# A change to a kernel

A Trainium2 kernel in raw Bass. Each change is traced through the code before it is run; then its result is given, and at the end why.

## The inputs

From the reference program:

~~~python
D_MODEL = 1024
BATCH = 1
SEQ = 512
DEPTH = 2
N_BRANCH = 4
BRANCH_WIDTH = D_MODEL // 2
POOL_WINDOWS = (2, 4, 8, 16)
POOL_GROUPS = len(POOL_WINDOWS)
POOL_GROUP_DIM = BRANCH_WIDTH // POOL_GROUPS
HGRN_HEAD_DIM = 128
HGRN_HEADS = BRANCH_WIDTH // HGRN_HEAD_DIM
HGRN_CHUNK = 64
GMLP_CHUNK = 128
GMLP_GROUPS = 4
GMLP_GROUP_DIM = BRANCH_WIDTH // GMLP_GROUPS
FOX_HEAD_DIM = 128
FOX_HEADS = BRANCH_WIDTH // FOX_HEAD_DIM
FOX_BLOCK = 128
N_IN = BRANCH_WIDTH * (1 + 4 + 2 + 3) + FOX_HEADS
PEER_HEADS = 8
PEER_N_KEYS = 128
PEER_N_EXPERTS = PEER_N_KEYS * PEER_N_KEYS
PEER_TOPK = 16
PEER_QUERY_DIM = 256
PEER_HALF = PEER_QUERY_DIM // 2
PEER_BLOCK = 128
ALPHA = (2.0 * DEPTH) ** 0.25
BETA = (8.0 * DEPTH) ** -0.25
LN_EPS = 1e-5
RMS_EPS = 1e-6
NEG_BIG = -1e30
kernel_name = "hybrid_pool_hgrn2_gmlp_fox_peer_deepnorm"
_drawn_inputs = setup_inputs
def setup_inputs(seed: int = 0) -> dict:
    key = jax.random.key(seed)
    ks = jax.random.split(key, 24)
    f32 = jnp.float32
    L, D, W = DEPTH, D_MODEL, BRANCH_WIDTH
    def nrm(k, shape, scale):
        return jax.random.normal(k, shape, f32) * scale
    return {
        "x": nrm(ks[0], (BATCH, SEQ, D), 1.0),
        "w_in": nrm(ks[1], (L, D, N_IN), D ** -0.5),
        "b_fox_f": nrm(ks[2], (L, FOX_HEADS), 0.1),
        "pool_w": nrm(ks[3], (L, POOL_GROUPS, POOL_GROUP_DIM, POOL_GROUP_DIM), POOL_GROUP_DIM ** -0.5),
        "pool_scale": 1.0 + nrm(ks[4], (L, W), 0.02),
        "hgrn_lb_logits": nrm(ks[5], (L, W), 0.1),
        "hgrn_norm_g": 1.0 + nrm(ks[6], (L, HGRN_HEAD_DIM), 0.02),
        "gmlp_ln_g": 1.0 + nrm(ks[7], (L, W), 0.02),
        "gmlp_ln_b": nrm(ks[8], (L, W), 0.02),
        "gmlp_ws": nrm(ks[9], (L, GMLP_GROUPS, GMLP_CHUNK, GMLP_CHUNK), 0.02),
        "gmlp_bs": 1.0 + nrm(ks[10], (L, GMLP_GROUPS, GMLP_CHUNK), 0.01),
        "w_gate": nrm(ks[11], (L, D, N_BRANCH * D), D ** -0.5),
        "b_gate": nrm(ks[12], (L, N_BRANCH * D), 0.02),
        "w_branch": nrm(ks[13], (L, N_BRANCH, W, D), BETA * W ** -0.5),
        "w_out": nrm(ks[14], (L, D, D), BETA * D ** -0.5),
        "ln1_g": 1.0 + nrm(ks[15], (L, D), 0.02),
        "ln1_b": nrm(ks[16], (L, D), 0.02),
        "peer_wq": nrm(ks[17], (L, D, PEER_HEADS * PEER_QUERY_DIM), D ** -0.5),
        "peer_keys": nrm(ks[18], (L, 2, PEER_HEADS, PEER_N_KEYS, PEER_HALF), PEER_HALF ** -0.5),
        "peer_u": nrm(ks[19], (L, PEER_N_EXPERTS, D), D ** -0.5),
        "peer_v": nrm(ks[20], (L, PEER_N_EXPERTS, D), BETA),
        "ln2_g": 1.0 + nrm(ks[21], (L, D), 0.02),
        "ln2_b": nrm(ks[22], (L, D), 0.02),
    }
def setup_inputs(seed=0):
    import zlib
    import numpy as np
    out = dict(_drawn_inputs(seed))
    spreads = {}
    factors = {'b_fox_f': 3.092,
     'pool_scale': 3.573,
     'hgrn_lb_logits': 8.0,
     'hgrn_norm_g': 4.133,
     'gmlp_ln_g': 29.332,
     'gmlp_ln_b': 29.96,
     'gmlp_bs': 14.59,
     'b_gate': 4.354}
    for name, (base, spread) in spreads.items():
        noise = np.random.default_rng([zlib.crc32(name.encode()), seed]).standard_normal(out[name].shape)
        drawn = base * np.exp(spread * noise) if base else spread * noise
        out[name] = __import__('jax').numpy.asarray(drawn.astype(out[name].dtype))
    for name, factor in factors.items():
        out[name] = (out[name] * factor).astype(out[name].dtype)
    return out
~~~

## The kernel

This version passes the check below. Parts that the changes do not touch are left out, as marked.

~~~python
import math
from contextlib import ExitStack
import concourse.bass as bass
from concourse import mybir
F32 = mybir.dt.float32
F32R = mybir.dt.float32r
U32 = mybir.dt.uint32
U16 = mybir.dt.uint16
ALU = mybir.AluOpType
ACT = mybir.ActivationFunctionType
AX = mybir.AxisListType.X
ds = bass.ds
P = 128
D_MODEL = 1024
SEQ = 512
DEPTH = 2
KT = D_MODEL // P
NT = SEQ // P
W = D_MODEL // 2
WT = W // P
POOL_WINDOWS = (2, 4, 8, 16)
PEER_HEADS = 8
TOPK = 16
PAIRS = PEER_HEADS * TOPK
N_LISTS = 2 * PEER_HEADS
ALPHA = (2.0 * DEPTH) ** 0.25
LN_EPS = 1e-5
RMS_EPS = 1e-6
NEG_BIG = -1e30
LOWEST = -3.0e38
FOX_SCALE = float(P) ** -0.5
LEVELS = (64, 32, 16, 8)
DIAG = 8
EC = 4
NG = P // EC
FAR = P
TD = SEQ - FAR
DT = TD // P
TB = 32
NTB = TD // TB
AHEAD_ROUTE = 12
AHEAD_SPREAD = 3
# ... lines 43 to 50 stand in the diff
FAR_PER_GROUP = FAR_DOTS + (13,) * 6 + (4,) * 11 + (3,) * 2 + (0,) * 2
WIDE = 4
N_CAND = WIDE * TOPK + (TOPK - WIDE) * WIDE
T_POOL, T_HQ, T_GU, T_FQ, T_HF, T_FK = range(6)
N_HI, N_HG, N_GV, N_FV = range(4)
W_IN_ORDER = (0, 1, 5, 7, 2, 8, 3, 4, 6, 9)
def make_link(eng, sem, start=0):
    done = [0]
    def link(ins):
        done[0] += 1
        ins.then_inc(sem, 1)
        eng.wait_ge(sem, start + done[0])
    link.done = done
    return link
def as_f32(v):
    return v.bitcast(F32)
def matmul_split(nc, out, lhsT, rhs, first, last):
    (lh, ll), (rh, rl) = lhsT, rhs
    nc.tensor.matmul(out, lh, rl, start=first, stop=False)
    nc.tensor.matmul(out, lh, rh, start=False, stop=False)
    return nc.tensor.matmul(out, ll, rh, start=False, stop=last)
def matmul_high(nc, out, high, rhs, first):
    rh, rl = rhs
    nc.tensor.matmul(out, high, rl, start=first, stop=False)
    nc.tensor.matmul(out, high, rh, start=False, stop=False)
def build_program(nc, a):
    with ExitStack() as whole:
        class Signals:
            def __init__(self):
                self.named, self.held = {}, ExitStack()
            def __call__(self, name):
                if name not in self.named:
                    self.named[name] = self.held.enter_context(nc.semaphore(name))
                return self.named[name]
            def clear(self, pool):
                for signal in self.named.values():
                    pool.sem_clear(signal)
            def release(self):
                self.held.close()
        sem = Signals()
        layers_seen = {}
        def sb(ctx, name, shape, dt=F32, side="left"):
            n = layers_seen[name] = layers_seen.get(name, -1) + 1
# ... lines 94 to 234 left out
        def enter_stage(layer, projT, projN, w_ff, ffT, peer_before, load_next, first_block):
            n_T, n_N = 3, 2
            n_pairs = n_T + n_N
            with ExitStack() as ctx:
# ... lines 239 to 254 left out
                with nc.Block() as block:
                    @block.sync
                    def _(sp):
# ... lines 258 to 288 left out
                        with sp.Fori(0, n_T - 1) as i:
# ... lines 290 to 300 left out
                    def _(pe):
# ... lines 302 to 343 left out
                        with pe.Fori(1, n_T + 1) as j:
# ... lines 345 to 355 left out
                    def pairs_after_first(eng, split, copy, parity):
# ... lines 357 to 362 left out
                        with eng.Fori(1, n_T) as j:
# ... lines 364 to 374 left out
                    def _(act):
                        def copy(o, i):
                            return nc.scalar.activation(o, i, ACT.Copy)
                        def high(j, b):
                            if isinstance(j, int) and j == 1:
                                act.wait_ge(mm_done, 7 + b)
                            elif not isinstance(j, int) or j:
# ... lines 382 to 443 left out
        def query_stage(layer, merged, early, keys, mixed, qT, load_next, raw, wo_in):
            with ExitStack() as ctx:
# ... lines 446 to 451 left out
                rows = [keys[:, 8 * i:8 * i + 8, :].rearrange("p l n -> p (l n)") for i in range(2)]
# ... lines 453 to 631 left out
        for layer in range(DEPTH):
            with ExitStack() as upper:
# ... lines 634 to 670 left out
                with ExitStack() as ffn:
# ... lines 672 to 674 left out
                    with ExitStack() as ctx:
                        with ExitStack() as until_projected:
                            mixed = sb(until_projected, "mixed", [P, 2, KT, SEQ], F32R)
                        qT = sb(ctx, "qT", [P, 4, 4, SEQ])
                        keys = sb(ctx, "keys", [P, N_LISTS, P])
                        load_u = first_u("rt", NG_FULL)
                        def load_next(sp):
                            sp.dma_start(keys[:], a["peer_keys"][layer]).then_inc(peer("rt_keys_in"), 16)
                            for r in range(2):
                                load_u(sp, r)
                        query_stage(layer, merged, far.rows, keys, mixed, qT, load_next, w_raw, wo_in)
                        projecting.close()
                        uh = sb(kept, "u_high", [P, EC, KT, P], F32R, side="right")
                        ul = sb(kept, "u_low", [P, EC, KT, P], F32R, side="right")
                        u = (ur, uh, ul)
                        route_stage(nc, a, layer, sb, peer, bank, qT, keys, (xh, xl), u, first_u("sp", NG_FULL + AHEAD_ROUTE),
                                    ident, iota_row, rowT, colT, gateT, far)
                    storing = spread_stage(nc, a, layer, sb, peer, bank, (xh, xl), u, first_u("ex", 0), iota_row, rowT, colT, gateT)
                first_block = [merged[:].rearrange("p k n -> p (k n)"), *(v[:].rearrange("p c k n -> p (c k n)") for v in (uh, ul))]
                def closing_norm(ctx):
                    return Norm(ctx, "cl", first_block[0][:, 0:DT * D_MODEL].rearrange("p (t d) -> p t d", d=D_MODEL), None,
                                far.rows[:, 0, :], far.rows[:, 1, :])
                experts_stage(nc, a, layer, sb, peer, bank, xh, xl, u, far, storing, sem, closing_norm, first_block, project_sems())
        kept.close()
def merge_stage(nc, a, layer, sb, sem, bank, projT, xh, xl, spare, merged, wo_raw, wo_in, clear_entered):
    KW = KT + WT
    with ExitStack() as ctx:
        brh = sb(ctx, "brh", [P, 2, WT, SEQ], F32R)
        brl = sb(ctx, "brl", [P, 2, WT, SEQ], F32R)
        raw = sb(ctx, "mg_raw", [P, 2, KW, P])
        wh = sb(ctx, "mg_wh", [P, 2, KW, P], F32R)
        wl = sb(ctx, "mg_wl", [P, 2, KW, P], F32R)
        b_gate = sb(ctx, "b_gate", [P, KT, 4])
        gate = sb(ctx, "gate", [P, 2, SEQ])
        prod = sb(ctx, "prod", [P, 2, SEQ])
        loaded = [sem(f"mg_loaded{b}") for b in range(2)]
        logits_in = [sem(f"mg_logits_in{b}") for b in range(2)]
        full_in = [sem(f"mg_full_in{b}") for b in range(2)]
        bias_in = sem("mg_bias_in")
        br_high, br_low = sem("mg_br_high"), sem("mg_br_low")
        w_high = sem("mg_w_high")
        w_low = sem("mg_w_low")
        gate_mm = sem("mg_gate_mm")
        br_mm = sem("mg_br_mm")
        gated = sem("mg_gated")
# ... lines 720 to 726 stand in the diff
            with eng.Fori(0, KT // 2) as i:
                for b in range(2):
                    body(KT * m + 2 * i + b, 2 * i + b, b)
        first_full = projT[:, 4:6].rearrange("p j h t -> p j (h t)")[:, :, 0:KW * P].rearrange("p j (k n) -> p j k n", n=P)
        def raw_of(n, b):
            if isinstance(n, int) and n < 2:
                return spare[:].rearrange("p (b k n) -> p b k n", b=2, n=P)[:, n]
            if isinstance(n, int) and n in (GATES_AHEAD, GATES_AHEAD + 1):
                return first_full[:, b]
            return raw[:, b, needed(n)]
        def needed(n):
            return slice(KT if isinstance(n, int) and n < GATES_AHEAD else 0, KW)
        def round_of(n, b):
            if isinstance(n, int):
                return 16 * (n // 2) + 16 if n < GATES_AHEAD else 16 * (n // 2)
            return 8 * (n - b)
        with nc.Block() as block:
            @block.sync
            def _(sp):
                sp.dma_start(b_gate[:], a["b_gate"][layer]).then_inc(bias_in, 16)
                def load(n, m, dt, b):
                    sp.dma_start(raw[:, b, needed(n)], a["w_merge"][layer, m, dt, :, needed(n)]).then_inc(loaded[b], 16)
                def load_logits(n):
                    sp.dma_start(gate[:, n % 2, :], a["gate_logits"][n]).then_inc(logits_in[n % 2], 16)
                for n in range(2):
                    load_logits(n)
                for n in range(2, 4):
                    load(n, n // KT, n % KT, n % 2)
                for b in range(2):
                    n = GATES_AHEAD + b
                    sp.dma_start(first_full[:, b], a["w_merge"][layer, n // KT, n % KT]).then_inc(full_in[b], 16)
                for n in range(2, GATES_AHEAD):
                    sp.wait_ge(prods, n + 1)
                    load_logits(n)
# ... lines 761 to 773 stand in the diff
                            load(n, m, 2 * i + b, b)
            @block.gpsimd
            def _(pool):
                clear_entered(pool)
            @block.tensor
            def _(pe):
                pe.sem_inc(br_mm, 2)
                for m in range(4):
                    if m:
                        pe.wait_ge(br_low, WT + m)
                    def multiply(n, dt, b):
                        if isinstance(n, int) and n == 0:
                            pe.wait_ge(w_high, 1)
                            for k in range(WT):
                                pe.wait_ge(br_high, k + 1)
                                nc.tensor.matmul(bank[2][:], wh[:, 0, KT + k, :], brh[:, 0, k, :], start=k == 0, stop=False)
                            pe.wait_ge(w_low, 3)
                            for k in range(WT):
                                pe.wait_ge(br_low, k + 1)
                                nc.tensor.matmul(bank[2][:], wh[:, 0, KT + k, :], brl[:, 0, k, :], start=False, stop=False)
                                mm = nc.tensor.matmul(bank[2][:], wl[:, 0, KT + k, :], brh[:, 0, k, :], start=False, stop=k == WT - 1)
                            mm.then_inc(br_mm, 1)
                            return
                        if isinstance(n, int) and n == GATES_AHEAD:
                            pe.wait_ge(w_high, n + 1)
                            pe.wait_ge(gated, n + 1)
                            for k in range(KT):
                                matmul_high(nc, bank[b][:], wh[:, b, k, :], (xh[:, k, :], xl[:, k, :]), k == 0)
                            pe.wait_ge(w_low, n + 3)
                            for k in range(KT):
                                mm = nc.tensor.matmul(bank[b][:], wl[:, b, k, :], xh[:, k, :], start=False, stop=k == KT - 1)
                            mm.then_inc(gate_mm, 1)
                        else:
                            pe.wait_ge(w_low, n + 3)
                        if not isinstance(n, int) or n > GATES_AHEAD:
                            pe.wait_ge(gated, n + 1)
                            for k in range(KT):
                                mm = matmul_split(nc, bank[b][:], (wh[:, b, k, :], wl[:, b, k, :]), (xh[:, k, :], xl[:, k, :]),
                                                  k == 0, k == KT - 1)
                            mm.then_inc(gate_mm, 1)
                        pe.wait_ge(prods, n + 1)
                        for k in range(WT):
                            mm = matmul_split(nc, bank[2 + b][:], (wh[:, b, KT + k, :], wl[:, b, KT + k, :]),
                                              (brh[:, m % 2, k, :], brl[:, m % 2, k, :]), k == 0, k == WT - 1)
                        mm.then_inc(br_mm, 1)
                    units(pe, m, multiply)
            @block.scalar
            def _(act):
                act.sem_inc(gated, 2)
                def split_branch(m):
                    if m >= 2:
                        act.wait_ge(br_mm, KT * (m - 1) + 2)
                    parts = [slice(k, k + 1) for k in range(WT)] if m == 0 else [slice(0, WT)]
                    for part in parts:
                        nc.scalar.activation(brh[:, m % 2, part], projT[:, m, part], ACT.Copy).then_inc(br_high, 1)
                def high(n, b):
                    act.wait_ge(br_mm, n + 1)
                    if isinstance(n, int) and n in (GATES_AHEAD, GATES_AHEAD + 1):
                        act.wait_ge(full_in[b], 16)
                    else:
                        act.wait_ge(loaded[b], round_of(n, b))
                    nc.scalar.activation(wh[:, b, needed(n)], raw_of(n, b), ACT.Copy).then_inc(w_high, 1)
                high(0, 0)
                split_branch(0)
                high(1, 1)
                act.wait_ge(bias_in, 16)
                for m in range(4):
                    if m in (0, 2):
                        split_branch(m + 1)
                    def sigmoids(n, dt, b, last=False):
                        here = isinstance(n, int) and n < GATES_AHEAD
                        if here:
                            act.wait_ge(logits_in[b], round_of(n, b))
                        else:
                            act.wait_ge(gate_mm, n + 1 - GATES_AHEAD)
                            act.wait_ge(prods, n + 1)
# ... lines 850 to 856 stand in the diff
                    else:
                        with act.Fori(0, KT // 2 - 1) as i:
                            for b in range(2):
                                sigmoids(KT * m + 2 * i + b, 2 * i + b, b)
                        for b in range(2):
                            sigmoids(KT * m + KT - 2 + b, KT - 2 + b, b, last=True)
            @block.vector
            def _(dve):
                V = nc.vector
                dve.sem_inc(w_low, 2)
                dve.sem_inc(prods, 2)
                dve.sem_inc(added, 2)
                def split_branch(m):
                    if m:
                        dve.wait_ge(br_high, WT + m)
                        V.tensor_tensor(brl[:, m % 2], projT[:, m], as_f32(brh[:, m % 2]), ALU.subtract).then_inc(br_low, 1)
                        return
                    for k in range(WT):
                        dve.wait_ge(br_high, k + 1)
                        V.tensor_tensor(brl[:, 0, k], projT[:, 0, k], as_f32(brh[:, 0, k]), ALU.subtract).then_inc(br_low, 1)
                def low(n, b):
                    dve.wait_ge(w_high, n + 1)
                    V.tensor_tensor(wl[:, b, needed(n)], raw_of(n, b), as_f32(wh[:, b, needed(n)]),
                                    ALU.subtract).then_inc(w_low, 1)
                low(0, 0)
                split_branch(0)
                low(1, 1)
                for m in range(4):
                    if m in (0, 2):
                        split_branch(m + 1)
                    def products(n, dt, b, last=False):
                        dve.wait_ge(gated, n + 3)
                        dve.wait_ge(br_mm, n + 3)
                        dve.wait_ge(added, n + 1)
                        if m == 0:
                            V.tensor_tensor(merged[:, dt, :], gate[:, b, :], bank[2 + b][:], ALU.mult).then_inc(prods, 1)
                            V.engine_nop().then_inc(added, 1)
                        else:
                            V.tensor_tensor(prod[:, b, :], gate[:, b, :], bank[2 + b][:], ALU.mult).then_inc(prods, 1)
                            dve.wait_ge(prods, n + 3)
# ... lines 897 to 903 stand in the diff
                    else:
                        with dve.Fori(0, KT // 2 - 1) as i:
                            for b in range(2):
                                products(KT * m + 2 * i + b, 2 * i + b, b)
                        for b in range(2):
                            products(KT * m + KT - 2 + b, KT - 2 + b, b, last=True)
class HiddenAhead:
    def __init__(self, nc, a, layer, ctx, sb, sem, bank, x, u, load_next, stage, first, groups, next_stage):
        self.nc, self.a, self.layer, self.bank, self.x, self.first = nc, a, layer, bank, x, first
        self.ur, self.uh, self.ul = u
        self.load_next, self.groups = load_next, groups
        self.next_in, self.next_high, self.next_low, self.next_mm = (
            sem(f"{next_stage}_{n}") for n in ("u_in0", "u_high", "u_low", "h_mm"))
        self.hid = sb(ctx, f"ahead{first}_hid", [P, EC, TD])
        self.u_in = [sem(f"{stage}_u_in{r}") for r in range(2)]
        self.h_out = [sem(f"ah{first}_h_out{r}") for r in range(2)]
        self.u_high = sem(f"{stage}_u_high")
        self.u_low = sem(f"{stage}_u_low")
        self.h_mm = sem(f"{stage}_h_mm")
        self.h_act = sem(f"{stage}_h_act")
    def load(self, sp, n, r):
        H = EC // 2
        sp.wait_ge(self.u_low, EC * n + H * r + H)
        sp.dma_start(self.ur[:, H * r:H * r + H],
                     self.a["peer_u"][self.layer, NG_FULL + self.first + n, :, H * r:H * r + H]).then_inc(self.u_in[r], 16)
    def store(self, sp, n, r):
        H = EC // 2
        sp.wait_ge(self.h_act, EC * n + H * r + H + 4)
        sp.dma_start(self.a["hidden"][self.first + n, :, H * r:H * r + H], self.hid[:, H * r:H * r + H]).then_inc(self.h_out[r], 16)
    def load_for_next_stage(self, sp, groups, r):
        H = EC // 2
        sp.wait_ge(self.u_low, EC * groups + H * r + H)
        self.load_next(sp, r)
    def loads_and_stores(self, sp, groups):
        with sp.Fori(0, groups - 1) as n:
            for r in range(2):
                self.load(sp, n + 1, r)
            for r in range(2):
                self.store(sp, n, r)
        for r in range(2):
            self.load_for_next_stage(sp, groups, r)
        for r in range(2):
# ... lines 946 to 1025 left out
def route_stage(nc, a, layer, sb, sem, bank, qT, keys, x, u, load_next, ident, iota_row, rowT, colT, gateT, far):
    H, K = PEER_HEADS, TOPK
    with ExitStack() as ctx:
# ... lines 1029 to 1062 left out
        with nc.Block() as block:
# ... lines 1064 to 1079 left out
            def _(pe):
                def score(t):
                    for j in range(4):
                        pe.wait_ge(sc_ready, 4 * t + j + 1)
                        for q in range(4):
                            n = 4 * j + q
                            mm = nc.tensor.matmul(bank[j][:, q * P:(q + 1) * P], qT[:, n // 4, n % 4, t * P:(t + 1) * P],
                                                  keys[:, n, :], start=True, stop=True)
# ... lines 1088 to 1243 left out
def spread_stage(nc, a, layer, sb, sem, bank, x, u, load_next, iota_row, rowT, colT, gateT):
    STEP = 16
    with ExitStack() as ctx:
        ahead = HiddenAhead(nc, a, layer, ctx, sb, sem, bank, x, u, load_next, "sp", AHEAD_ROUTE, AHEAD_SPREAD, "ex")
# ... lines 1248 to 1262 left out
        assert STEPS == 2 * CHUNKS
# ... lines 1264 to 1368 left out
def experts_stage(nc, a, layer, sb, sem, bank, xh, xl, u, far, storing, projected, closing_norm, first_block, pj):
    V, A = nc.vector, nc.scalar.activation
    H = EC // 2
    with ExitStack() as ctx:
# ... lines 1373 to 1400 left out
        norm = closing_norm(ctx)
# ... lines 1402 to 1406 left out
        def groups(eng, start, stop, body):
            with eng.Fori(0, (stop - start) // 2) as i:
# ... lines 1409 to 1412 left out
        with nc.Block() as block:
            @block.sync
            def _(sp):
# ... lines 1416 to 1437 left out
                with sp.Fori(0, NG_FULL - 3) as n:
# ... lines 1439 to 1446 left out
                with sp.Fori(0, (NG_AHEAD - 2) // 2) as i:
# ... lines 1448 to 1538 left out
            def _(act):
# ... lines 1540 to 1544 left out
                def gelu(n, b, c):
                    act.wait_ge(h_mm, EC * n + c + 5)
                    if not isinstance(n, int) or n >= 2:
# ... lines 1548 to 1693 left out
def mixer_stage(nc, a, layer, sb, sem, mg_loaded, bank, x, spare, projT, projN, ffT, ident, lvl_mask, neg_mask, head_sel,
# ... lines 1695 to 1697 left out
    with ExitStack() as ctx:
# ... lines 1699 to 1732 left out
        params_in = {n: sem(f"mx_{n}_in") for n in ("poolw", "pools", "normg", "ws", "bs", "lng", "lnb", "bfox")}
# ... lines 1734 to 1751 left out
        after = ([(("level", i), 2) for i in range(NL + 1)] + [(("keys", 0), 1)] + [(("tile", t), 1) for t in range(NT)]
# ... lines 1753 to 1757 left out
        first_step[("end", 0)] = range(at, UNITS + 3)
# ... lines 1759 to 1761 left out
        def raw_gate(n):
            return gl_raw[:, n % 2] if 0 < n < GATES_EARLY else spare[:].rearrange("p (k n) -> p k n", n=P)
        def load_gate(sp, n):
            if n > GATES_EARLY:
# ... lines 1766 to 1777 left out
        def bank_of_gate(n):
            return bank[n % 2] if n < GATES_EARLY else bank[3]
        def multiply_gate(pe, n, start=0, stop=KT):
            if start == 0:
                if n >= GATES_EARLY:
                    pe.wait_ge(gl_ready, n)
                elif n >= 2:
                    pe.wait_ge(gl_ready, n - 1)
            if start == 0 and stop == KT:
                pe.wait_ge(gl_high, n + 1)
                for k_in in range(KT):
                    matmul_high(nc, bank_of_gate(n)[:], gl_wh[:, n % 2, k_in, :], (x[0][:, k_in, :], x[1][:, k_in, :]), k_in == 0)
                pe.wait_ge(gl_low, n + 1)
                for k_in in range(KT):
                    mm = nc.tensor.matmul(bank_of_gate(n)[:], gl_wl[:, n % 2, k_in, :], x[0][:, k_in, :], start=False, stop=k_in == KT - 1)
                mm.then_inc(gl_mm, 1)
                return
            if start == 0:
                pe.wait_ge(gl_low, n + 1)
            for k_in in range(start, stop):
                mm = matmul_split(nc, bank_of_gate(n)[:], (gl_wh[:, n % 2, k_in, :], gl_wl[:, n % 2, k_in, :]),
                                  (x[0][:, k_in, :], x[1][:, k_in, :]), k_in == 0, k_in == KT - 1)
            if stop == KT:
                mm.then_inc(gl_mm, 1)
        def keep_gate(act, n):
            act.wait_ge(gl_mm, n + 1)
            if n >= 2:
                act.wait_ge(gl_out[n % 2], 16 * (n // 2))
            nc.scalar.activation(gl_kept[:, n % 2, :], bank_of_gate(n)[:], ACT.Copy).then_inc(gl_ready, 1)
            if n + 2 < GATES_AHEAD:
                high_gate(act, n + 2)
        with nc.Block() as block:
            @block.sync
            def _(sp):
                load_gate(sp, 1)
                for name, dst, src in (
                        ("bfox", b_fox, a["b_fox_f"][layer]), ("poolw", pool_w, a["pool_w"][layer]),
# ... lines 1815 to 1818 left out
                    sp.dma_start(dst[:], src).then_inc(params_in[name], 16)
                sp.dma_start(bs_row[:].rearrange("p g t -> p (g t)"),
                             a["gmlp_bs"][layer].partition_broadcast(P)).then_inc(params_in["bs"], 16)
                for n in range(GATES_AHEAD - 2):
# ... lines 1823 to 1825 left out
                sp.wait_ge(gl_low, GATES_AHEAD)
# ... lines 1827 to 1829 left out
                for n in range(GATES_AHEAD - 2, GATES_AHEAD):
                    sp.wait_ge(gl_ready, n + 1)
                    sp.dma_start(a["gate_logits"][n], gl_kept[:, n % 2, :]).then_inc(gl_out[n % 2], 16)
                for b in range(2):
                    sp.wait_ge(gl_out[b], 16 * (GATES_AHEAD // 2))
            @block.gpsimd
            def _(pool):
                nc.gpsimd.memset(fones[:], 1.0).then_inc(fones_done, 1)
                low_gate(pool, 0)
                low_gate(pool, 1)
                pool.wait_ge(params_in["ws"], 16)
                nc.gpsimd.affine_select(out=ws[:], in_=ws[:], compare_op=ALU.is_ge, fill=0.0, base=0,
                                        pattern=[[0, WT], [1, P]], channel_multiplier=-1).then_inc(ws_masked, 1)
                for n in range(2, GATES_AHEAD):
                    low_gate(pool, n)
            @block.tensor
            def _(pe):
                def logits(n):
                    h, t = divmod(n, NT)
                    cols = (t + 1) * P
                    b = bank[4 + n % 2]
                    if n >= 2:
                        pe.wait_ge(fx_exp, n - 1)
                    nc.tensor.matmul(b[:, 0:cols], fq[:, h, t * P:(t + 1) * P], fk[:, h, 0:cols], start=True, stop=False)
                    nc.tensor.matmul(b[:, 0:cols], cum[:, 0, t * P:(t + 1) * P], head_sel[:, h, 0:1].to_broadcast([WT, cols]), start=False, stop=False)
                    nc.tensor.matmul(b[:, 0:cols], head_sel[:, h, :], cum[:, 1, 0:cols], start=False, stop=False)
                    nc.tensor.matmul(b[:, t * P:cols], ident[:], neg_mask[:], start=False, stop=True).then_inc(fx_mm, 1)
                def turn(n):
                    pe.wait_ge(fx_p, n + 1)
                    if n:
                        pe.wait_ge(fx_pt, n)
                    for j in range(n % NT + 1):
                        mm = nc.tensor.transpose(bank[6][:, j * P:(j + 1) * P], prob[:, n % 2, j * P:(j + 1) * P], ident[:])
                    mm.then_inc(fx_turned, 1)
                def attend(n):
                    h, t = divmod(n, NT)
                    if t == 0 and h:
                        pe.wait_ge(fx_kept, h)
                    pe.wait_ge(fx_pt, n + 1)
                    for j in range(t + 1):
                        mm = nc.tensor.matmul(bank[7][:, t * P:(t + 1) * P], fv[:, j, h * P:(h + 1) * P],
                                              probT[:, n % 2, j * P:(j + 1) * P], start=(j == 0), stop=(j == t))
                    mm.then_inc(fx_o, 1)
                def fox(s, between=()):
                    if s + 1 < UNITS:
                        logits(s + 1)
                    for n, start, stop in between:
                        multiply_gate(pe, n, start, stop)
                    if 0 <= s - 1 < UNITS:
# ... lines 1879 to 1888 stand in the diff
                    multiply_gate(pe, n)
                pe.wait_ge(ws_masked, 1)
                pe.wait_ge(gnorm, 1)
                for g in range(WT):
                    if g < 2:
                        pe.wait_ge(pool_kept, 3 + g)
                    else:
                        pe.wait_ge(gm_used, g - 1)
                    for t in range(NT):
                        mm = nc.tensor.matmul(bank[6 + g % 2][:, t * P:(t + 1) * P], gv[:, t, g * P:(g + 1) * P], ws[:, g, :],
                                              start=True, stop=True)
                    mm.then_inc(gm_mm, 1)
# ... lines 1901 to 1910 stand in the diff
                pe.wait_ge(fq_ready, 1)
                pe.wait_ge(c_ready, 2)
                pe.wait_ge(gm_used, WT)
                logits(0)
                for i in range(NL + 1):
                    pe.wait_ge(lvl_x, i + 1)
                    kk = tmp[i % 2] if i < NL else tmp[1]
                    qq = tmp[i % 2] if i < NL else tmp[0]
                    for t in range(NT):
                        at = NT * i + t
                        if at >= 3:
                            pe.wait_ge(att_done, at - 2)
                        elif t == 0:
                            pe.wait_ge(gl_ready, GATES_EARLY)
                        for h in range(WT):
                            mm = nc.tensor.matmul(bank[at % 3][:, h * P:(h + 1) * P], kk[:, h, t * P:(t + 1) * P],
                                                  qq[:, h, t * P:(t + 1) * P], start=True, stop=True)
                        mm.then_inc(lvl_mm, 1)
                    fox_and_gates(("level", i))
                pe.wait_ge(kd_x, 1)
                for t in range(NT):
                    at = NT * (NL + 1) + t
                    if t < 3:
                        pe.wait_ge(att_done, at - 2)
                    else:
                        pe.wait_ge(kd_kept, t - 2)
                    for h in range(WT):
                        mm = nc.tensor.transpose(bank[at % 3][:, h * P:(h + 1) * P], tmp[0][:, h, t * P:(t + 1) * P], ident[:])
                    mm.then_inc(kd_turned, 1)
                fox_and_gates(("keys", 0))
                pe.wait_ge(kd_kept, NT)
                pe.wait_ge(qin_x, 1)
                for t in range(NT):
                    if t < NT - 1:
                        if t:
                            pe.wait_ge(s_upd, t)
                        for h in range(WT):
                            mm = nc.tensor.matmul(bank[2][:, h * P:(h + 1) * P], tmp[1][:, t, h * P:(h + 1) * P],
                                                  val[:, t, h * P:(h + 1) * P], start=True, stop=True)
                        mm.then_inc(ds_mm, 1)
                    if t >= 2:
                        pe.wait_ge(o_kept, t - 1)
                    if t:
# ... lines 1954 to 1963 left out
                for n, start, stop in gates_at[("end", 0)]:
                    multiply_gate(pe, n, start, stop)
# ... lines 1966 to 1970 left out
                fox_steps(fox, ("end", 0))
            @block.scalar
            def _(act):
# ... lines 1974 to 1979 left out
                    if s < UNITS:
                        cols = (s % NT + 1) * P
                        act.wait_ge(fx_max, s + 1)
                        if s >= 2:
                            act.wait_ge(fx_turned, s - 1)
                        A(prob[:, s % 2, 0:cols], bank[4 + s % 2][:, 0:cols], ACT.Exp, bias=fmax[:, s:s + 1],
                          accum_out=fsum[:, s:s + 1]).then_inc(fx_exp, 1)
                    n = s - 1
                    if 0 <= n < UNITS:
                        cols = (n % NT + 1) * P
                        act.wait_ge(fx_turned, n + 1)
                        if n >= 2:
                            act.wait_ge(fx_o, n - 1)
                        A(probT[:, n % 2, 0:cols], bank[6][:, 0:cols], ACT.Copy).then_inc(fx_pt, 1)
                high_gate(act, 0)
                A(flat(k), flat(k), ACT.Sigmoid, scale=-1.0).then_inc(sig_done, 1)
                high_gate(act, 1)
                A(flat(gv), flat(gv), ACT.Gelu_apprx_tanh).then_inc(gv_act, 1)
                A(flat(gu), flat(gu), ACT.Gelu_apprx_tanh).then_inc(gu_act, 1)
                keep_gate(act, 0)
                act.wait_ge(fz_ready, 1)
                link(A(fz[:, 1, :], fz[:, 1, :], ACT.Exp))
                keep_gate(act, 1)
                act.wait_ge(k_ready, 1)
                A(flat(tmp[0]), flat(k), ACT.Ln, bias=1.0, scale=-1.0).then_inc(logf_done, 1)
                A(fz[:, 1, :], fz[:, 1, :], ACT.Ln, bias=1.0).then_inc(fz_exp, 1)
                act.wait_ge(gvar, 1)
                A(gstd[:], gstd[:], ACT.Sqrt).then_inc(gsqrt, 1)
                A(flat(q), flat(q), ACT.Silu).then_inc(q_act, 1)
                keep_gate(act, 2)
                act.wait_ge(params_in["pools"], 16)
                for g in range(WT):
                    act.wait_ge(pool_mm, g + 1)
                    A(pin[:, g, :], bank[4 + g][:], ACT.Copy, scale=pool_scale[:, g:g + 1]).then_inc(pool_kept, 1)
                A(flat(hg), flat(hg), ACT.Silu).then_inc(hg_act, 1)
                keep_gate(act, 3)
                for i in range(NL):
                    act.wait_ge(lvl_d, i + 1)
                    A(flat(tmp[i % 2]), flat(tmp[i % 2]), ACT.Exp).then_inc(lvl_e, 1)
                    if i == 1:
                        for n in range(4, GATES_EARLY):
                            keep_gate(act, n)
# ... lines 2022 to 2055 stand in the diff
                      scale=norm_g[:, 0:1])
                fox_steps(fox, ("end", 0))
            @block.vector
            def _(dve):
                link = make_link(dve, chain)
                def fox(s):
                    n = s - 1
                    if 0 <= n < UNITS:
                        cols = (n % NT + 1) * P
                        dve.wait_ge(fx_exp, n + 1)
                        link(V.reciprocal(fsum[:, n:n + 1], fsum[:, n:n + 1]))
                        V.tensor_scalar(prob[:, n % 2, 0:cols], prob[:, n % 2, 0:cols], fsum[:, n:n + 1], None,
                                        ALU.mult).then_inc(fx_p, 1)
                    if s < UNITS:
                        cols = (s % NT + 1) * P
                        dve.wait_ge(fx_mm, s + 1)
                        V.tensor_reduce(fmax[:, s:s + 1], bank[4 + s % 2][:, 0:cols], AX, ALU.max, negate=True).then_inc(fx_max, 1)
                def blocks(v, r):
                    return v.rearrange("p h (n two r) -> p (h n) two r", two=2, r=r)
                def exponents(i):
                    h = LEVELS[i]
                    n = WT * SEQ // (2 * h)
                    if i >= 2:
                        dve.wait_ge(lvl_mm, NT * (i - 1))
                    x, b = blocks(tmp[i % 2][:], h), blocks(cumb, h)
                    anchor = b[:, :, 0, h - 1:h].to_broadcast([P, n, h])
                    V.tensor_tensor(x[:, :, 0, :], anchor, b[:, :, 0, :], ALU.subtract)
                    V.tensor_tensor(x[:, :, 1, :], b[:, :, 1, :], anchor, ALU.subtract).then_inc(lvl_d, 1)
                src = pin
                for i, w in enumerate(POOL_WINDOWS):
                    dst, sh = tmp[i % 2][:], w // 2
                    V.tensor_tensor(dst[:, i:, sh:], src[:, i:, sh:], src[:, i:, 0:SEQ - sh], ALU.add)
                    link(V.tensor_copy(dst[:, i:, 0:sh], src[:, i:, 0:sh]))
                    link(V.tensor_tensor(prob[:, 0, 0:16], dst[:, i, 0:16], pool_rc[:, i, :], ALU.mult))
                    V.tensor_tensor(pin[:, i, 0:16], prob[:, 0, 0:16], pin[:, i, 0:16], ALU.subtract)
                    V.scalar_tensor_tensor(out=pin[:, i, 16:], in0=dst[:, i, 16:], scalar=1.0 / w,
                                           in1=pin[:, i, 16:], op0=ALU.mult, op1=ALU.subtract).then_inc(diff_ready, 1)
                    dve.wait_ge(diff_ready, i + 1)
                    src = dst
                dve.wait_ge(params_in["bfox"], 16)
                link(V.tensor_scalar(fz[:, 0, :], ffT[:], b_fox[:, 0:1], None, ALU.add))
                link(V.tensor_scalar(fz[:, 1, :], fz[:, 0, :], -1.0, None, ALU.mult))
                V.tensor_tensor(fz[:, 1, :], fz[:, 0, :], fz[:, 1, :], ALU.min).then_inc(fz_ready, 1)
# ... lines 2099 to 2122 left out
                dve.wait_ge(params_in["lng"], 16)
                link(V.tensor_tensor(gv, gv, lng_row[:].unsqueeze(1).to_broadcast([P, NT, W]), ALU.mult))
                dve.wait_ge(params_in["lnb"], 16)
# ... lines 2126 to 2133 left out
                dve.wait_ge(params_in["bs"], 16)
# ... lines 2135 to 2141 left out
                dve.wait_ge(gl_low, GATES_EARLY)
# ... lines 2143 to 2158 left out
                for i in range(NL):
# ... lines 2160 to 2162 left out
                    if i:
                        fox_steps(fox, ("level", i - 1))
# ... lines 2165 to 2174 left out
                fox_steps(fox, ("level", NL - 1))
# ... lines 2176 to 2183 left out
                fox_steps(fox, ("level", NL))
                fox_steps(fox, ("keys", 0))
# ... lines 2186 to 2204 left out
                fox_steps(fox, ("norm", 0))
# ... lines 2206 to 2211 left out
                fox_steps(fox, ("end", 0))
# ... lines 2213 to 2215 left out
def kernel(**inputs):
# ... lines 2217 to 2252 left out
    a["gate_logits"] = nc.dram_tensor("gate_logits_scratch", (GATES_AHEAD, P, SEQ), F32, kind="Internal").ap()
# ... lines 2254 to 2260 left out
~~~

## The check

Each version is built for the chip and then run in the instruction-level simulator with its race detector on. The run must end, and the outputs must be finite and agree with the reference within bounds. A version can fail by a data race, a semaphore race, a deadlock, NaN or inf, wrong values, a read of memory that it has not written, or a refusal by the build. The simulator fills memory that was never written with NaN and refuses most reads of bytes that still belong to an earlier tile.

## Change 1, to the kernel above

~~~diff
--- before.py
+++ after.py
@@ -43,8 +43,8 @@
 SPLIT_AHEAD = 2
 NG_AHEAD = AHEAD_ROUTE + AHEAD_SPREAD
 NG_FULL = NG - NG_AHEAD
-GATES_EARLY = 8
-GATES_AHEAD = 14
+GATES_EARLY = 9
+GATES_AHEAD = 16
 N_EXPERTS = P * P
 RING = 5
 FAR_DOTS = (13,) * 8 + (12,) * 2
@@ -720,7 +720,7 @@
         prods = sem("mg_prods")
         added = sem("mg_added")
         def units(eng, m, body):
-            if m < 2:
+            if m < 3:
                 for n in range(KT):
                     body(KT * m + n, n, n % 2)
                 return
@@ -761,13 +761,13 @@
                     sp.wait_ge(w_low, n + 3)
                     following = n + 2 if n + 2 < GATES_AHEAD else n + 4
                     load(following, following // KT, following % KT, n % 2)
-                assert GATES_AHEAD + 2 == 2 * KT
+                assert GATES_AHEAD == 2 * KT
                 for m in range(2, 4):
                     if m == 2:
                         wo = wo_raw[:].rearrange("p (k n) -> p k n", n=D_MODEL)
                         for j in range(2):
                             sp.dma_start(wo[:, 2 * j:2 * j + 2, :], a["w_out"][layer, :, 2 * j:2 * j + 2, :]).then_inc(wo_in[j], 16)
-                    with sp.Fori(1 if m == 2 else 0, KT // 2) as i:
+                    with sp.Fori(2 if m == 2 else 0, KT // 2) as i:
                         for b in range(2):
                             n = KT * m + 2 * i + b
                             sp.wait_ge(w_low, n + 1)
@@ -850,7 +850,7 @@
                         nc.scalar.activation(gate[:, b, :], gate[:, b, :] if here else bank[b][:], ACT.Sigmoid, bias=b_gate[:, dt, m:m + 1] if isinstance(dt, int) else b_gate[:, ds(dt, 1), m]).then_inc(gated, 1)
                         if not last:
                             high(n + 2, b)
-                        if isinstance(n, int) and n == GATES_AHEAD:
+                        if isinstance(n, int) and n == 2 * KT - 2:
                             split_branch(2)
                     if m < 3:
                         units(act, m, sigmoids)
@@ -897,7 +897,7 @@
                             V.tensor_tensor(merged[:, ds(dt, 1), :], merged[:, ds(dt, 1), :], prod[:, b:b + 1, :], ALU.add).then_inc(added, 1)
                         if not last:
                             low(n + 2, b)
-                        if isinstance(n, int) and n == GATES_AHEAD:
+                        if isinstance(n, int) and n == 2 * KT - 2:
                             split_branch(2)
                     if m < 3:
                         units(dve, m, products)
@@ -1879,10 +1879,11 @@
                         turn(s - 1)
                     if 0 <= s - 2 < UNITS:
                         attend(s - 2)
-                pe.wait_ge(params_in["poolw"], 16)
                 for g in range(WT):
                     if g % 2 == 0:
                         multiply_gate(pe, g // 2)
+                    if g == 0:
+                        pe.wait_ge(params_in["poolw"], 16)
                     pe.wait_ge(diff_ready, g + 1)
                     nc.tensor.matmul(bank[4 + g][:], pool_w[:, g, :], pin[:, g, :], start=True, stop=True).then_inc(pool_mm, 1)
                 for n in range(2, 6):
@@ -1901,10 +1902,11 @@
                     if g == 1:
                         multiply_gate(pe, 6)
                 multiply_gate(pe, 7)
-                gates_at = {("level", 0): [(8, 0, 5)], ("level", 1): [(8, 5, 8)], ("level", 2): [(9, 0, 3)],
-                            ("level", 3): [(9, 3, 8), (10, 0, 8)], ("level", 4): [(11, 0, 8)],
-                            ("keys", 0): [(12, 0, 4)], ("tile", 1): [(12, 4, 8)],
-                            ("norm", 0): [(13, 0, 4)], ("end", 0): [(13, 4, 8)]}
+                multiply_gate(pe, 8)
+                gates_at = {("level", 0): [(9, 0, 5)], ("level", 1): [(9, 5, 8)], ("level", 2): [(10, 0, 3)],
+                            ("level", 3): [(10, 3, 8), (11, 0, 8)], ("level", 4): [(12, 0, 8), (13, 0, 3)],
+                            ("keys", 0): [(13, 3, 8)], ("tile", 1): [(14, 0, 4)],
+                            ("norm", 0): [(14, 4, 8)], ("end", 0): [(15, 0, 8)]}
                 def fox_and_gates(part):
                     for at, s in enumerate(first_step[part]):
                         fox(s, gates_at.get(part, ()) if at == 0 else ())
@@ -2022,34 +2024,34 @@
                     if i:
                         fox_steps(fox, ("level", i - 1))
                     if i == 2:
-                        keep_gate(act, 8)
+                        keep_gate(act, 9)
                 act.wait_ge(lvl_d, NL + 1)
                 link(A(flat(tmp[1]), flat(tmp[0]), ACT.Exp, scale=-1.0))
                 A(flat(tmp[0]), flat(tmp[0]), ACT.Exp).then_inc(lvl_e, 1)
-                keep_gate(act, 9)
+                keep_gate(act, 10)
                 fox_steps(fox, ("level", NL - 1))
-                keep_gate(act, 10)
+                keep_gate(act, 11)
                 act.wait_ge(kd_d, 1)
                 A(flat(tmp[0]), flat(tmp[0]), ACT.Exp).then_inc(kd_e, 1)
                 link(A(decay[:], cumb.rearrange("p h (t n) -> p h t n", n=P)[:, :, :, P - 1], ACT.Exp))
                 A(flat(cumb), flat(cumb), ACT.Exp).then_inc(kd_e, 1)
                 fox_steps(fox, ("level", NL))
-                keep_gate(act, 11)
+                keep_gate(act, 12)
                 for t in range(NT):
                     act.wait_ge(kd_turned, t + 1)
                     A(tmp[1][:, t, :], bank[(NT * (NL + 1) + t) % 3][:], ACT.Copy).then_inc(kd_kept, 1)
                 fox_steps(fox, ("keys", 0))
+                keep_gate(act, 13)
                 for t in range(NT):
                     act.wait_ge(o_mm, t + 1)
                     A(tmp[0][:, t, :], bank[t % 2][:], ACT.Copy).then_inc(o_kept, 1)
                     fox_steps(fox, ("tile", t))
-                    if t == 1:
-                        keep_gate(act, 12)
                 act.wait_ge(ss_ready, 1)
                 A(rms[:], ss[:], ACT.Sqrt).then_inc(ss_sqrt, 1)
                 fox_steps(fox, ("norm", 0))
+                keep_gate(act, 14)
                 act.wait_ge(params_in["normg"], 16)
-                keep_gate(act, 13)
+                keep_gate(act, 15)
                 for t in range(NT):
                     act.wait_ge(o_turned, t + 1)
                     A(q[:, :, t * P:(t + 1) * P], bank[t if t < 3 else 4][:].rearrange("p (h n) -> p h n", h=WT), ACT.Copy,
~~~

### Trace

1. The diff, hunk by hunk.
 - Constants: GATES_EARLY 8→9, GATES_AHEAD 14→16; the scratch `gate_logits` becomes (16, P, SEQ).
 - merge `units`: m = 2 is now unrolled with integer n.
 - merge sync: assertion, and the m = 2 Fori starts at 2 instead of 1.
 - merge scalar and vector: `split_branch(2)` is triggered at n == 14, as a literal of KT rather than through GATES_AHEAD.
 - mixer tensor: the `poolw` wait moves behind gate 0; gate 8 goes before the levels; `gates_at` is renumbered to 9..15.
 - mixer scalar: `keep_gate` is renumbered and moved around tiles and norm.

2. Merge `units`. With `m < 3` unrolled, n for m = 2 is 16..23 as integers. GATES_AHEAD = 16, so n == 16 and 17 are the full tiles from `first_full`: `raw_of` returns `first_full[:, b]` for n in (16, 17), and `high` waits `full_in[b]`. The sync prefetch loads n = 16, 17 with n // 8 = 2 and n % 8 = 0, 1, so w_merge[2, 0..1]. These indices agree.

3. `first_full` lives in `projT[:, 4:6]`. Are those two planes free at merge start? T_HF = 4 and T_FK = 5 are mixer inputs; the merge block follows the mixer block, and the address range is unchanged by the diff. Branch outputs read in merge are projT[:, 0..3]. No overlap arises.

4. Which slots and counts does sync load? Before m ≥ 2, for n from 2 the load of `following = n + 2 if n + 2 < 16 else n + 4`. The loop header stands in unprinted lines 757 to 760; the printed head is `sp.wait_ge(w_low, n + 3)`. In the old version the Fori started at i = 1 for m = 2, so its first load was n = 18; the early loop had to cover loads up to 17, namely n = 13 → 17 and n = 12 → 16. But 14 and 15 were the full tiles, so loads were 2..13, then 16, 17: n from 2 to 13, where 10, 11 gave 12, 13, and 12, 13 gave 16, 17. So the loop runs to GATES_AHEAD (n in range(2, GATES_AHEAD)), matching the printed `for n in range(2, GATES_AHEAD)`. New: n = 2..13 loads 4..15, n = 14, 15 loads 18, 19. The Fori then starts at i = 2, n = 20, 21. Full coverage: 2..15, 18..23, then 24..31.

5. Loaded counts. Slot b = 0 loads are 2, 4, ..., 14 (7 loads), then 18. `round_of(2)` = 16·1+16 = 32 for n < GATES_AHEAD, although load 2 is the first load into `loaded[0]`, 16. What supplies the other 16? `raw_of` for n < 2 uses `spare`, with `high(0, 0)` waiting `loaded[0]` ≥ 16; the mixer takes `mg_loaded` as a parameter and so loads `spare` on those semaphores. Then load n gives 16·(n/2+1): load 14 gives 128 = round_of(14) = 16·7+16. Load 18 gives 144 = 16·9 = round_of(18). Load 30 gives 240 = round_of(30), and the loop form 8·(n−b) gives 240. Odd slots match by the same formula.

6. Slot reuse. `load(n+2)` into slot b needs w_low of n: the counter starts at 2, so `wait_ge(w_low, n + 3)` means low(n) done; low(n) follows w_high(n), so both readers are done. For load 18 issued at n = 14, low(14) is done; tile 16 does not use `raw`. In the Fori, `sp.wait_ge(w_low, n + 1)` at n = 20 means low(18) done, the last reader of slot 0. At n = 21, low(19). That closes the ring.

7. Logits. `load_logits(n)` for n in 2..15 waits `prods ≥ n + 1`, i.e. products(n−2) done, which reads gate[:, b] last. Sigmoid(16) writes gate[:, 0] after `prods ≥ 17`, products(14) done. `round_of` for n = 15 gives 128, the eighth load of slot 1. Does sync's interleaving stall? load_logits(n) and load(following) share one loop; prods(n−2) needs weights up to n−2, loaded earlier, and w_low n needs tile n, loaded at trip n−2. At n = 14, low(14) is issued after products(12), which logits 12 and tile 12 feed. No wait points forward.

8. Tensor queue at n = 16. The special case waits w_high ≥ 17, which counts high(0..16): high(16) is issued in sigmoids(14). gated ≥ 17 with start 2 means sigmoids(14) done, and bank[0] is free for the gate sum. w_low ≥ 19 means low(16). gate_mm becomes 1; sigmoid(16) waits `n + 1 - GATES_AHEAD` = 1. At n = 17 the general path waits w_low ≥ 20, gated ≥ 18, gives gate_mm 2. But at m = 2 start the tensor first waits `br_low ≥ WT + 2` = 6.

9. Does `split_branch(2)` come in time? br_low: 4 from m = 0, 5 from split 1 at the m = 0 start, 6 from split 2. Scalar runs it in sigmoids(14) after `high(16)`, waiting `br_mm ≥ KT·1 + 2` = 10, i.e. multiply(0..7) done; n = 14 is past that. brh slot 0 was last read in m = 0, so the overwrite is ordered. Vector runs it in products(14) after low(16). For br_mm at products(14): n + 3 = 17 needs multiply(14), which precedes the m = 2 wait. low(16) waits only on scalar high(16): `br_mm ≥ 17` is multiply(14). No cycle. split_branch(3) at m = 2 start: scalar waits br_mm ≥ 18, which means multiply(15) done and precedes m = 2 on tensor; projT[:, 3] is not in first_full. It comes before sigmoids(16) in the scalar queue while products(15) comes earlier on vector. Sigmoids(15) needs no tile later than 17, which sync prefetches, so this closes.

10. m = 2 unrolled with m = 3 looping. `last` defaults False, so sigmoids(23) calls high(25, 1) with integer 25: round_of = 16·12 = 192. Load 25 is loaded[1]'s: 1..15 gives 8, 19, 21, 23, 25 gives 12, so 192. In the vector's `products` with integer dt, unprinted lines handle merged; the printed `ds(dt, 1)` with an integer dt takes a one-wide slice, and m = 1 already passes integers there. `b_gate[:, dt, m:m+1]` is [P, 1].

11. Mixer tensor opening. Moving `poolw` behind gate 0 keeps it before the first read of pool_w, in g = 0. Gates 0 and 1 run there, 2..5 next, 6, 7, then 8. Gate 8 uses n < 9, so bank[8 % 2] = bank[0]. `multiply_gate(8)` waits gl_ready ≥ 7, so gate 6's bank is read out; gl_high ≥ 9 and gl_low ≥ 9.

12. Is there a cycle for gl_high 9? `keep_gate(n)` ends with high_gate(n+2), so high 8 follows keep_gate(6), in level i = 1's loop over range(4, 9): keep 4..8. Gates 4..8 are all multiplied before the level matmuls, except that keep runs after act's `lvl_d ≥ 2` and vector's level work. Vector waits `gl_low ≥ GATES_EARLY` = 9 at line 2142, before `for i in range(NL)` at line 2159, which is where the level exponents are issued.

13. Follow that. gl_low 9 is low_gate(0..8) on gpsimd. low_gate(8) needs high_gate(8), issued at the end of keep_gate(6). On the scalar queue keep_gate(6) sits in `if i == 1`, behind `act.wait_ge(lvl_d, 2)`. lvl_d = 2 comes from `exponents(1)`. Is exponents called before line 2142? Lines 2135 to 2141 and 2143 to 2158 are not printed. Under the old constants gl_low ≥ 8 needs high_gate(7), from keep_gate(5), also in the i == 1 block behind lvl_d 2. So the same dependency stood in a passing kernel, and exponents(0) and (1) must be issued before line 2142. The new need, keep_gate(6), lies in the same block: gl_mm ≥ 7 requires gate 6, multiplied at g == 1 of gmlp, which needs `pool_kept` and gm_used only for g ≥ 2. keep_gate(6) itself is after keep_gate(5), needing nothing later.

14. Does gate 6 wait on vector past line 2142? It sits after g = 1, before the g = 2 wait `gm_used ≥ 1`; if gm_used is incremented after line 2142, placement matters: gates 0..6 are ahead of g = 2 on tensor provided the g == 1 test follows the matmuls. gl_low for gate 6 comes from high 6, keep_gate(4). So gl_low 9 is reachable without gm_used.

15. Level matmuls. at = 0 waits gl_ready ≥ GATES_EARLY = 9: keep_gate(8) has read bank[0]. keep_gate(8) is in the scalar i == 1 block and needs gate 8, ahead of the levels on tensor; nothing there waits for a level matmul. logits(0) waits gm_used 4 and follows gate 8.

16. Late gates use bank[3] one at a time. multiply(n ≥ 9) waits gl_ready ≥ n, i.e. keep_gate(n−1). Gate 9 in level 0 and 1: split ranges (0,5), (5,8) cover 8; high 9 from keep_gate(7). Level 1's tensor part ends gate 9; scalar keeps it at i = 2 after fox level 1. Gate 10 at level 2 waits gl_ready 10 = keep 9, which follows lvl_d 3 and fox level 1. Scalar before that waits for fox units of level 0 and 1, earlier on tensor. Gate 10 finishes in level 3, gate 11 there waits gl_ready 11 = keep 10.

17. keep 10 in scalar follows lvl_d NL+1 = 5 and precedes fox level NL−1 = 3. Gate 11 is inside `between` of level 3's first fox, after logits(s+1), whose fx_exp wait is on the previous unit, in level 2. The scalar's fox level 2 runs at i = 3, earlier. lvl_d 5 from vector follows fox level 2 at i = 3. Old: keep 9 at that place and gate 10 in level 3, the same shape. Gate 12 in level 4 waits keep 11, after scalar fox level 3: closes. Gate 13 (0,3) also in level 4, before turn and attend, waits gl_ready ≥ 13 = keep_gate(12).

18. Where is keep 12? After `fox_steps(fox, ("level", NL))` with NL = 4 on scalar. Can scalar's fox level 4 finish while tensor sits in level 4's `between`? Tensor's fox(s) does logits(s+1), then gates 12 and 13, then turn(s−1). Scalar's fox(s) does exp for s (fx_max(s), from logits(s), issued earlier), then waits `fx_turned ≥ n + 1` with n = s−1, i.e. turn(s−1) done. turn(s−1) stands behind gate 13's `pe.wait_ge(gl_ready, 13)` on the in-order tensor queue. keep 12 stands behind that fx_turned on scalar. If level 4's first s is a unit step with 0 ≤ s−1 < 16, this is a cycle.

19. Does s satisfy that? `after` gives `(("level", i), 2)` for each of the five levels, so s = 0,1 | 2,3 | 4,5 | 6,7 | 8,9; level 4's first s is 8. turn(7) waits behind gate 13, and scalar fox(8) waits fx_turned ≥ 8. fx_turned is 7 after turn(6) in fox(7). In the old table each place held at most the gate whose predecessor was kept before that part; level 4 held only gate 11, needing keep 10, before kd_d. Here gate 13 needs keep 12, behind the same part's turn. `start == 0` with (13, 0, 3) does take the gl_ready branch, since n ≥ 9.

20. The remaining gates briefly: 14 at tile 1 needs keep 13, after keys fox; 15 at end needs keep 14, after norm fox. Both are ordered behind earlier parts. `gl_out` counts 16·(n // 2) and the final 128 follow 8 stores per slot.

21. Weighing: the merge side and the early gates close. The certain fault is in the mixer at level 4: tensor waits for gl_ready 13, scalar waits for fx_turned 8 ahead of the keep_gate(12) that would raise it. No schedule escapes, since both queues are in order. The forecast is a hang.

Verdict before the run: it deadlocks (chance of passing: 4 in 100).

### Result

The version deadlocked.

~~~text
DeadlockException: Deadlock detected!
simulate(): machine quiescent with 10 timeline(s) still parked — deadlock:
  Core 0: ACT waits for PE, PE waits for ACT.
  The program has branches, so an instruction said to be still to come may never run.
  Core 0: ACT is stuck at I-2396 (EventSemaphore, just before kernel.py:1995): mx_fx_turned (Sem187) is 7 and must be >= 8. PE I-1973 (Matmult, kernel.py:1862) would add 1, but comes 14 instructions after I-1958, where PE is stuck; 24 more instructions would add to it.
  Core 0: PE is stuck at I-1958 (EventSemaphore, just before kernel.py:69): mx_gl_ready (Sem197) is 12 and must be >= 13. ACT I-2406 (Activation, kernel.py:1806) would add 1, but comes 7 instructions after I-2396, where ACT is stuck; 19 more instructions would add to it.
  Core 0: SP is stuck at I-1323 (DMACopy, kernel.py:1825): mx_gl_ready (Sem197) is 12 and must be >= 13. ACT I-2406 (Activation, kernel.py:1806) would add 1, but comes 7 instructions after I-2396, where ACT is stuck; 19 more instructions would add to it.
  Core 0: DVE is stuck at I-2747 (Reciprocal, kernel.py:2068): mx_fx_exp (Sem185) is 9 and must be >= 10. ACT I-2400 (Activation, kernel.py:1987) would 
~~~

## Trying a fix

Steps 18 and 19 found it: PE holds turn(7), so mx_fx_turned stays 7 of 8, while gate 13's opening waits for mx_gl_ready 13 (it is 12), which ACT raises in keep_gate(12), behind that wait. Gate 13 has to start in ("keys", 0), where keep_gate(12) is reachable.

~~~diff
--- before.py
+++ after.py
@@ -1905,6 +1905,6 @@
                 multiply_gate(pe, 8)
                 gates_at = {("level", 0): [(9, 0, 5)], ("level", 1): [(9, 5, 8)], ("level", 2): [(10, 0, 3)],
-                            ("level", 3): [(10, 3, 8), (11, 0, 8)], ("level", 4): [(12, 0, 8), (13, 0, 3)],
-                            ("keys", 0): [(13, 3, 8)], ("tile", 1): [(14, 0, 4)],
+                            ("level", 3): [(10, 3, 8), (11, 0, 8)], ("level", 4): [(12, 0, 8)],
+                            ("keys", 0): [(13, 0, 8)], ("tile", 1): [(14, 0, 4)],
                             ("norm", 0): [(14, 4, 8)], ("end", 0): [(15, 0, 8)]}
                 def fox_and_gates(part):
~~~

Level 4 then issues turn(7) and turn(8) behind gate 12 alone, whose keep_gate(11) precedes ACT's fox there. ACT reaches keep_gate(12), and gate 13 runs whole in keys before keep_gate(13). Gates 14 and 15 wait for keeps behind earlier parts, and all sixteen gates stay ahead. The remaining risk is what the hang hid: the last loads into spare, in left-out lines, and the merge with its new counts. The printed counts close, so a pass is likelier than not. Chance of passing: 80 in 100.

The patched version passed the check.

The pass confirms that the cycle is gone and that the left-out loads and the merge counts hold under the check; the patched version was not run on a chip. It cures the fault, keeps sixteen gates ahead, and gives up the first three steps of gate 13 in level 4. "Gate 13 has to start in `("keys", 0)`" is too strong: `keep_gate(act, 12)` before ACT's `fox_steps(fox, ("level", NL))` would also close it.

## Why change 1 failed

The rule comes from the in-order queues and from `fox`, which runs the gates of `between` before `turn(s - 1)`: a late gate may open in a part only if ACT keeps its predecessor before its own fox steps of that part. The old table kept this in level 4, where gate 11 needed only gate 10. A chip should hang too: the Trainium skill's "Debugging Trainium Hangs" counts unsatisfiable semaphore waits among the causes; not run.

The trace in hindsight. The forecast of the trace was right, by the real cause. Steps 17 to 19 decided it. Step 19 rests s = 8 on `after` with its continuation left out; the message's counts confirm it. Step 13 inferred the placement of the exponents from left-out lines. Three remarks in the trace are false, and the verdict rests on none of them. Step 4 says that the early loop's header is unprinted, but `for n in range(2, GATES_AHEAD):` is printed, as the same step later says; the loads it counts are right. Step 10 says that unprinted lines handle `merged` in `products`, but the whole body is printed between the kernel and the diff. Step 12 says that the level exponents are issued at the loop of line 2159; by step 13's own argument the first two must come before the wait at line 2142. The patched version passed, which bears out the closing of the merge side and of the gates after 13 under the check.

To carry over. When work that waits on another engine's counter is moved earlier within an in-order queue, check that the engine raising the counter does not first wait for something this queue issues after the moved work.
